# A change to a kernel

A Trainium2 kernel in Tile. Each change is traced through the code before it is run; then its result is given, and at the end why.

## The inputs

From the reference program:

~~~python
D_MODEL = 1024
BATCH = 1
SEQ = 512
DEPTH = 2
EPS = 1e-6
CONV_WIDTH = 3
A_HEADS = 8
A_HEAD_DIM = 64
A_WIDTH = A_HEADS * A_HEAD_DIM
POOL_WINDOWS = (2, 4, 8, 16)
B_GROUPS = len(POOL_WINDOWS)
B_GROUP_DIM = 128
B_WIDTH = B_GROUPS * B_GROUP_DIM
EVEN_IN = 3 * A_WIDTH + B_WIDTH
EVEN_MIX = A_WIDTH + B_WIDTH
CHUNK = 128
C_HEADS = 8
C_HEAD_DIM = 128
C_WIDTH = C_HEADS * C_HEAD_DIM
D_FF = 2816
N_EVEN = (DEPTH + 1) // 2
N_ODD = DEPTH // 2
kernel_name = "hybrid_conv_pool_sgu_trunk"
_drawn_inputs = setup_inputs
def setup_inputs(seed: int = 0) -> dict:
    key = jax.random.key(seed)
    ks = jax.random.split(key, 20)
    f32 = jnp.float32
    nrm = lambda k, shape, s: jax.random.normal(k, shape, f32) * s
    return {
        "x": nrm(ks[0], (BATCH, SEQ, D_MODEL), 1.0),
        "norm_mix": 1.0 + nrm(ks[1], (DEPTH, D_MODEL), 0.05),
        "norm_ffn": 1.0 + nrm(ks[2], (DEPTH, D_MODEL), 0.05),
        "final_norm": 1.0 + nrm(ks[3], (D_MODEL,), 0.05),
        "w_in_even": nrm(ks[4], (N_EVEN, D_MODEL, EVEN_IN), D_MODEL ** -0.5),
        "conv_a": nrm(ks[5], (N_EVEN, CONV_WIDTH, A_WIDTH), CONV_WIDTH ** -0.5),
        "w_pool": nrm(ks[6], (N_EVEN, B_GROUPS, B_GROUP_DIM, B_GROUP_DIM), B_GROUP_DIM ** -0.5),
        "pool_scale": 1.0 + nrm(ks[7], (N_EVEN, B_WIDTH), 0.1),
        "w_out_even": nrm(ks[8], (N_EVEN, EVEN_MIX, D_MODEL), EVEN_MIX ** -0.5),
        "w_in_odd": nrm(ks[9], (N_ODD, D_MODEL, 2 * C_WIDTH), D_MODEL ** -0.5),
        "sgu_norm": 1.0 + nrm(ks[10], (N_ODD, C_WIDTH), 0.05),
        "w_spatial": nrm(ks[11], (N_ODD, C_HEADS, CHUNK, CHUNK), CHUNK ** -0.5),
        "b_spatial": 1.0 + nrm(ks[12], (N_ODD, C_HEADS, CHUNK), 0.05),
        "w_out_odd": nrm(ks[13], (N_ODD, C_WIDTH, D_MODEL), C_WIDTH ** -0.5),
        "w_ffn_gate": nrm(ks[14], (DEPTH, D_MODEL, D_FF), D_MODEL ** -0.5),
        "w_ffn_up": nrm(ks[15], (DEPTH, D_MODEL, D_FF), D_MODEL ** -0.5),
        "conv_ffn": nrm(ks[16], (DEPTH, CONV_WIDTH, D_FF), CONV_WIDTH ** -0.5),
        "b_conv_ffn": nrm(ks[17], (DEPTH, D_FF), 0.02),
        "w_ffn_down": nrm(ks[18], (DEPTH, D_FF, D_MODEL), D_FF ** -0.5),
    }
def setup_inputs(seed=0):
    import zlib
    import numpy as np
    out = dict(_drawn_inputs(seed))
    spreads = {}
    factors = {'sgu_norm': 4.152, 'b_spatial': 2.868, 'b_conv_ffn': 5.152}
    for name, (base, spread) in spreads.items():
        noise = np.random.default_rng([zlib.crc32(name.encode()), seed]).standard_normal(out[name].shape)
        drawn = base * np.exp(spread * noise) if base else spread * noise
        out[name] = __import__('jax').numpy.asarray(drawn.astype(out[name].dtype))
    for name, factor in factors.items():
        out[name] = (out[name] * factor).astype(out[name].dtype)
    return out
~~~

## The kernel

This version passes the check below. Parts that the changes do not touch are left out, as marked.

~~~python
from contextlib import ExitStack
import concourse.bass as bass
import concourse.tile as tile
from concourse import mybir
from concourse._compat import with_exitstack
from concourse.masks import make_identity
F32 = mybir.dt.float32
F32R = mybir.dt.float32r
BF16 = mybir.dt.bfloat16
AF = mybir.ActivationFunctionType
ALU = mybir.AluOpType
PSUM = bass.MemoryType.PSUM
P = 128
D = 1024
S = 512
NK = D // P
NT = S // P
FF = 2816
NF = FF // P
EPS = 1e-6
WINDOWS = (2, 4, 8, 16)
PAD = 16
WARM = 8
LINE = 64
@with_exitstack
def tile_trunk(ctx: ExitStack, tc: tile.TileContext, x, norm_mix, norm_ffn, final_norm,
# ... lines 27 to 32 left out
    cp = ctx.enter_context(tc.tile_pool(name="cp", bufs=1))
    wp = ctx.enter_context(tc.tile_pool(name="wp", bufs=1))
    tp = ctx.enter_context(tc.tile_pool(name="tp", bufs=2))
    ps_mm = ctx.enter_context(tc.tile_pool(name="ps_mm", bufs=7, space=PSUM))
    ps_aux = ctx.enter_context(tc.tile_pool(name="ps_aux", bufs=1, space=PSUM))
    def mm_bank(name):
        return ps_mm.tile([P, 512], F32, tag="mm", name=name)
    def aux_bank(name):
        return ps_aux.tile([P, 512], F32, tag="aux", name=name)
    idle = tp.tile([P, 512], BF16, tag="rstd", name="idle")
# ... lines 43 to 46 left out
    ident = cp.tile([P, P], F32, name="ident")
    make_identity(nc, ident)
    small = cp.tile([P, LINE], F32, name="small")
    ones = small[:, :1]
    nc.gpsimd.memset(ones, 1.0)
    def params0():
        return params("0", [
            ("ca", conv_rows(conv_a[0]), 12), ("psc", rows_of(pool_scale[0]), 4),
            ("ffn", rows_of(norm_ffn[0]), NK), ("cf", conv_rows(conv_ffn[0]), 3 * NF),
            ("bf", rows_of(b_conv_ffn[0]), NF)])
    def params1():
        return params("1", [
            ("mix", rows_of(norm_mix[1]), NK), ("bsp", b_spatial[0], NK),
            ("ffn", rows_of(norm_ffn[1]), NK), ("cf", conv_rows(conv_ffn[1]), 3 * NF),
            ("bf", rows_of(b_conv_ffn[1]), NF)])
    inorder = tc.keep_in_program_order
    def behind(ins, first):
        if first is not None:
            tc.add_manual_dep(ins.ins, first.ins.name, mybir.DependencyInfo(
                mybir.DependencyClass.NoSync, mybir.DependencyReason.DATA), reason="order")
# ... lines 67 to 71 left out
    def params(layer, rows_, queue=nc.sync):
        rows = sum(n for _, _, n in rows_)
        pk = cp.tile([P, P], F32, tag="pk", bufs=1, name=f"pk{layer}")
        at, views = 0, {}
# ... lines 76 to 79 left out
        ps = aux_bank(f"prm_ps{layer}")
        nc.tensor.transpose(ps[:, :rows], pk[:rows, :], ident[:rows, :rows])
        sb = cp.tile([P, P], F32, tag="prm0" if layer == "0" else "prm1", name=f"prm{layer}")
        nc.vector.tensor_copy(sb[:, :rows], ps[:, :rows])
        def col(key, i):
            return sb[:, views[key] + i : views[key] + i + 1]
        return col
    def rows_of(ap):
        return ap.rearrange("(r p) -> r p", p=P)
    def conv_rows(ap):
        return ap.rearrange("w (r p) -> (w r) p", p=P)
    def fetch(src, a, b, name):
        raw = wp.tile([P, a, b], F32, tag="raw", bufs=4, name=f"raw_{name}")
        nc.sync.dma_start(raw, src)
        return raw, a, b, name
    def weights(src, a, b, name):
        return parts(*fetch(src, a, b, name))
    def summed(raw, a, b, name):
        hi = wp.tile([P, a, b], F32R, tag="whi", bufs=6, name=f"whi_{name}")
        lo = wp.tile([P, a, b], F32R, tag="wlo", bufs=6, name=f"wlo_{name}")
        nc.scalar.activation(lo, raw, AF.Copy, scale=-1.0)
        nc.gpsimd.dma_start(lo, raw, accum_op=ALU.add)
        nc.scalar.activation(hi, raw, AF.Copy)
        return hi, lo
    def parts(raw, a, b, name, after=(None, None)):
        hi = wp.tile([P, a, b], F32R, tag="whi", bufs=6, name=f"whi_{name}")
        lo = wp.tile([P, a, b], F32R, tag="wlo", bufs=6, name=f"wlo_{name}")
        behind(nc.scalar.activation(hi, raw, AF.Copy), after[1])
        behind(nc.vector.tensor_tensor(lo, raw, hi.bitcast(F32), ALU.subtract), after[0])
        return hi, lo
    def mm3(ps, lhs, rhs, start, stop):
        nc.tensor.matmul(ps, lhs[0], rhs[0], start=start, stop=False)
        nc.tensor.matmul(ps, lhs[0], rhs[1], start=False, stop=False)
        nc.tensor.matmul(ps, lhs[1], rhs[0], start=False, stop=stop)
    def group(name, outs, ks, lhs, rhs, tail, on_done, before=None, at_end=None):
        banks = {}
        head = max(0, len(ks) - tail)
        order = [(i, j) for i in range(head) for j in outs]
        order += [(i, j) for j in outs for i in range(head, len(ks))]
        at = -1
# ... lines 120 to 132 left out
    h = [cp.tile([P, S], F32, tag=f"h{k}", name=f"h{k}") for k in range(NK)]
    hg = [(cp.tile([P, S], F32R, name=f"hgh{k}"), cp.tile([P, S], F32R, name=f"hgl{k}"))
          for k in range(NK)]
    def hg_k(k):
        return hg[k][0], hg[k][1]
    class Norm:
        def __init__(self, name, gain):
            self.name, self.gain, self.n = name, gain, 0
            self.ssq = tp.tile([P, S], F32, tag="ssq", bufs=1, name=f"ssq_{name}")
        def add(self, k):
            g = self.gain(k)
            nc.scalar.activation(hg[k][0], h[k], AF.Copy, scale=g)
            nc.vector.scalar_tensor_tensor(hg[k][1], h[k], g, hg[k][0].bitcast(F32),
                                           op0=ALU.mult, op1=ALU.subtract)
            self.square(k)
        def square(self, k, order=lambda ins: ins):
            if self.n == 0:
                order(nc.scalar.activation(self.ssq, h[k], AF.Square))
            else:
                sq = tp.tile([P, S], F32, tag="sq", name=f"sq_{self.name}{k}")
                order(nc.scalar.activation(sq, h[k], AF.Square))
                nc.gpsimd.tensor_tensor(self.ssq, self.ssq, sq, ALU.add)
            self.n += 1
        def rstd_spread(self, order=lambda ins: ins):
            ps = aux_bank(f"ssr_{self.name}")
            for t in range(NT):
                order(nc.tensor.transpose(ps[:, t * P : (t + 1) * P],
                                          self.cols[:, t : t + 1].to_broadcast([P, P]), ident))
            r = tp.tile([P, S], F32, tag="rstd", name=f"rstd_{self.name}")
            nc.scalar.copy(r, ps)
            return r
        def rstd_cols(self, order=lambda ins: ins):
            ps = aux_bank(f"ssc_{self.name}")
            for t in range(NT):
                order(nc.tensor.matmul(ps[:, t : t + 1], self.ssq[:, t * P : (t + 1) * P],
                                       ones, start=True, stop=True))
            self.cols = inv_sqrt_cols(ps[:, :NT], NT, f"{self.name}c")
            return self.cols
    def work(key, n, name):
        if n == S:
            return tp.tile([P, S], F32, tag="sq", name=f"{key}_{name}")
        return tp.tile([P, LINE], F32, tag=key, bufs=1, name=f"{key}_{name}")[:, :n]
    def newton(ms, n, name, r):
        sd = work("sd", n, name)
        nc.scalar.activation(sd, ms, AF.Sqrt)
        nc.vector.reciprocal(r, sd)
        nc.vector.tensor_tensor(ms, ms, r, ALU.mult)
        nc.vector.scalar_tensor_tensor(ms, ms, -0.5, r, op0=ALU.mult, op1=ALU.mult)
    def inv_sqrt(r, ss, n, name):
        ms = work("ms", n, name)
        nc.vector.tensor_scalar(ms, ss, 1.0 / D, EPS, op0=ALU.mult, op1=ALU.add)
        newton(ms, n, name, r)
        nc.vector.scalar_tensor_tensor(r, ms, 1.5, r, op0=ALU.add, op1=ALU.mult)
    def inv_sqrt_cols(ss, n, name):
        r = tp.tile([P, LINE], F32, tag="rc", name=f"rc_{name}")[:, :n]
        inv_sqrt(r, ss, n, name)
        return r
    def split(pool, src, name, scale=1.0, tag="a", bufs=None):
        hi = pool.tile([P, S], F32R, tag=f"{tag}hi", bufs=bufs, name=f"{name}_hi")
        lo = pool.tile([P, S], F32R, tag=f"{tag}lo", bufs=bufs, name=f"{name}_lo")
        nc.scalar.activation(hi, src, AF.Copy, scale=scale)
        if isinstance(scale, float):
            nc.vector.tensor_tensor(lo, src, hi.bitcast(F32), ALU.subtract)
        else:
            nc.vector.scalar_tensor_tensor(lo, src, scale, hi.bitcast(F32),
                                           op0=ALU.mult, op1=ALU.subtract)
        return hi, lo
    def conv3(dst, src, w0, w1, w2):
        nc.vector.tensor_scalar_mul(dst, src[:, 0:S], w0)
        nc.vector.scalar_tensor_tensor(dst, src[:, 1 : S + 1], w1, dst, op0=ALU.mult, op1=ALU.add)
        nc.vector.scalar_tensor_tensor(dst, src[:, 2 : S + 2], w2, dst, op0=ALU.mult, op1=ALU.add)
    NPADDED = 3
    ROW = S + PAD
    rows3 = cp.tile([P, NPADDED * ROW + PAD], F32, name="rows3")
# ... lines 207 to 210 left out
    def padded_tile():
        turn[0] += 1
        return padded[turn[0] % NPADDED]
    def project(name, w, acts, ks, norm, before=None):
        for gi in range(2):
            c0 = gi * 512
# ... lines 217 to 223 left out
            def lhs(k, j):
                hi, lo, n = chunks[k]
                cs = slice(j * P, (j + 1) * P)
                return hi[:, n, cs], lo[:, n, cs]
            def done(j, ps):
                k = gi * 4 + j
                nc.vector.tensor_tensor(h[k], ps, h[k], ALU.add)
                if norm is not None:
                    norm.add(k)
            group(f"{name}{gi}", range(4), ks, lhs, lambda k, j: acts[k], 4, done,
                  before if gi == 0 else None)
    prm0 = prm1 = None
    def in_fetch(name, w, c0, k, n):
        return fetch(w[k * P : (k + n) * P, c0 : c0 + 512].rearrange("(k p) c -> p k c", p=P),
                     n, 512, f"{name}_{k}")
    def in_parts(chunks, k, raw, after=(None, None)):
        hi, lo = parts(*raw, after=after)
        for i in range(raw[1]):
            chunks[k + i] = hi[:, i, :], lo[:, i, :]
    def in_group(name, w, c0, lhs_is_weight, on_done, tail, chunks=None, before=None,
                 after=(None, None)):
        if chunks is None:
            chunks = {}
            for k in range(0, NK, 2):
                in_parts(chunks, k, in_fetch(name, w, c0, k, 2), after)
        def wt(k, j):
            cs = slice(j * P, (j + 1) * P)
            return chunks[k][0][:, cs], chunks[k][1][:, cs]
        def wt_wide(k, j):
            return chunks[k]
        def tokens(k, j):
            cs = slice(j * P, (j + 1) * P)
            return hg[k][0][:, cs], hg[k][1][:, cs]
        if lhs_is_weight:
            group(name, range(4), list(range(NK)), wt, lambda k, j: hg_k(k), tail, on_done, before)
        else:
            group(name, range(4), list(range(NK)), tokens, wt_wide, tail, on_done, before)
    def mixer0():
        nonlocal prm0
        w = w_in_even[0]
        with tc.tile_pool(name="m0", bufs=1) as mp:
# ... lines 265 to 268 left out
            def load(k, n):
                t = mp.tile([P, NT, n * P], F32, tag="four", bufs=5, name=f"xt{k}")
                nc.sync.dma_start(
                    t, x[:, k * P : (k + n) * P].rearrange("(t p) d -> p t d", p=P))
                for i in range(n):
                    xt[k + i] = t[:, :, i * P : (i + 1) * P]
                raws[k] = in_fetch("z", w, 1536, k, n)
            raws = {}
            fed = [None, None]
            def put_square(ins):
                fed[1] = inorder(ins)
            for k, n in ((0, 1), (1, 1), (2, 2), (4, 2)):
                load(k, n)
            def turn(k):
# ... lines 283 to 285 left out
                if k in raws:
                    raw, a, b, name = raws.pop(k)
                    hi = wp.tile([P, a, b], F32R, tag="whi", bufs=6, name=f"whi_{name}")
                    lo = wp.tile([P, a, b], F32R, tag="wlo", bufs=6, name=f"wlo_{name}")
# ... lines 290 to 305 left out
            def ahead(k):
                for i in (0, 1) if k == 0 else (k + 1,):
                    if i < NK:
                        turn(i)
            W = S + PAD
# ... lines 311 to 314 left out
            def z_copy(g, ps):
                zs[g] = mp.tile([P, S + LINE], F32, tag="z", bufs=2, name=f"z{g}")[:, :W]
                nc.gpsimd.memset(zs[g][:, :PAD], 0.0)
                nc.scalar.copy(zs[g][:, PAD:], ps)
            def z_done(g, ps):
                if g == 0:
                    norm.rstd_cols()
                elif g == 2:
                    rstd[0] = norm.rstd_spread()
                    z_pool(0)
                    z_pool(1)
                z_copy(g, ps)
                if g > 1:
                    z_pool(g)
            def z_pool(g):
# ... lines 330 to 332 left out
                while step < win:
                    s2 = mp.tile([P, S + LINE], F32, tag="zs", bufs=3, name=f"zs{g}_{step}")[:, :W]
# ... lines 335 to 338 left out
                pl = mp.tile([P, S], F32, tag="pl", bufs=2, name=f"pl{g}")
# ... lines 340 to 347 left out
            wpl = mp.tile([P, 4, P], F32, name="wpl")
            nc.sync.dma_start(wpl, w_pool[0].rearrange("g c d -> c g d"))
            wpl_hi = mp.tile([P, 4, P], F32R, name="wpl_hi")
            wpl_lo = mp.tile([P, 4, P], F32R, name="wpl_lo")
# ... lines 352 to 354 left out
            def c_done(j, ps):
                if j % 2 == 0:
                    ac["pair"] = mp.tile([P, 2, S], F32, tag="four", bufs=5, name=f"ac{j}")
                t = ac["pair"][:, j % 2, :]
                nc.vector.tensor_tensor(t, ps, rstd[0], ALU.mult)
                nc.gpsimd.tensor_tensor(t, t, rstd[0], ALU.mult)
                ac[j] = t
            in_group("ac", w, 512, True, c_done, 4, after=fed)
            cv = {}
            def v_done(j, ps):
                p = padded_tile()
                nc.vector.tensor_tensor(p[:, 2:], ps, ac[j], ALU.mult)
                if j % 2 == 0:
                    cv["pair"] = mp.tile([P, 2, S], F32, tag="four", bufs=5, name=f"cv{j}")
                t = cv["pair"][:, j % 2, :]
                conv3(t, p, *(prm0("ca", 4 * i + j) for i in range(3)))
                nc.gpsimd.tensor_tensor(t, t, rstd[0], ALU.mult)
                cv[j] = t
# ... lines 373 to 377 left out
            def b_done(j, ps):
                nc.vector.tensor_tensor(cv[j], ps, cv[j], ALU.mult)
                mix[j] = split(mp, cv[j], f"ya{j}", tag="mix", bufs=8)
            in_group("ab", w, 0, True, b_done, 4)
            nxt = Norm("f0", lambda k: prm0("ffn", k))
            project("oe", w_out_even[0], mix, [4, 5, 6, 7, 0, 1, 2, 3], nxt)
            return nxt
    PARTS = (((0, 2), 0, 2), ((4,), 2, 6), ((6, 8), 6, 10), ((10, 12), 10, 14),
             ((14, 16), 14, 18), ((18, 20), 18, 22))
    HALF = S // 2
    NP = NK // 2
    PAIRS = [k for i in range(NP) for k in (i, i + NP)]
    def ffn_weights(layer, f, order):
        cs = slice(f * P, (f + 2) * P)
        return {(key, half): fetch(
            (w_ffn_gate if key == "g" else w_ffn_up)[layer][half * 512 : (half + 1) * 512, cs]
            .rearrange("(k p) c -> p k c", p=P), 4, 256, f"{key}{layer}_{f}_{half}")
            for key, half in order}
    class Ffn:
        def __init__(self, layer, prm, norm, ap, sums):
            self.layer, self.prm, self.ap, self.acts = layer, prm, ap, {}
            self.norm, self.sums = norm, sums
            self.t23, self.t41 = {}, {}
            self.added = {"g": None, "u": None}
        def conv(self, t, ft):
            ap, prm, n = self.ap, self.prm, f"{self.layer}_{ft}"
            c = ap.tile([P, S], F32, tag="c", bufs=2, name=f"c{n}")
            nc.scalar.activation(c, t[:, 0:S], AF.Copy, scale=prm("cf", ft))
            for i in (1, 2):
                nc.vector.scalar_tensor_tensor(c, t[:, i : S + i], prm("cf", i * NF + ft), c,
                                               op0=ALU.mult, op1=ALU.add)
            return c
        def silu(self, c, ft):
            s = self.ap.tile([P, S], F32, tag="s", bufs=3, name=f"s{self.layer}_{ft}")
            nc.scalar.activation(s, c, AF.Silu, bias=self.prm("bf", ft))
            return s
        def act(self, ft, s):
            self.acts[ft] = split(self.ap, s, f"a{self.layer}_{ft}", tag="a", bufs=4)
        def pair_weights(self, f, order, by_dma=""):
            ch = {}
            for key, half in order:
                name = f"{key}{self.layer}_{f}_{half}"
                raw = wp.tile([P, 4, 2 * P], F32, tag="raw", bufs=4, name=f"raw_{name}")
                w = (w_ffn_gate if key == "g" else w_ffn_up)[self.layer][:, f * P : (f + 2) * P]
                w = w.rearrange("(h k p) c -> p h k c", h=2, p=P)
                for h_ in range(2):
                    nc.sync.dma_start(raw.rearrange("p (k h) c -> p h k c", h=2)[:, h_],
                                      w[:, h_, 2 * half : 2 * half + 2])
                ch[key, half] = (summed if key in by_dma else parts)(raw, 4, 2 * P, name)
            return ch
        def direct(self, f, normed, sets, ch, before=lambda i, j: None):
            layer = self.layer
            banks = {}
# ... lines 431 to 457 left out
        def normalize(self, kp):
            n, r = f"{self.layer}_{kp}", self.r
            x = self.ap.tile([P, 2, S], F32, tag="sum", bufs=3, name=f"x{n}")
            for i, k in enumerate((kp, kp + NP)):
                nc.vector.scalar_tensor_tensor(x[:, i, :], h[k], self.prm("ffn", k), r,
                                               op0=ALU.mult, op1=ALU.mult)
            def halves(dst, src):
                nc.scalar.activation(dst[0], src, AF.Copy)
                nc.vector.tensor_tensor(dst[1], src, dst[0].bitcast(F32), ALU.subtract)
            halves(hg[kp], x[:, 0, :])
            halves(hg[kp + NP], x[:, 1, :])
            b11, b12 = x[:, 0, :HALF], x[:, 0, HALF:]
            b21, b22 = x[:, 1, :HALF], x[:, 1, HALF:]
            t = self.ap.tile([P, 4, HALF], F32, tag="sum", bufs=3, name=f"t{n}")
            nc.vector.tensor_tensor(t[:, 1, :], b22, b12, ALU.subtract)
            nc.vector.tensor_tensor(t[:, 0, :], t[:, 1, :], b11, ALU.add)
            nc.vector.tensor_tensor(t[:, 3, :], b12, b11, ALU.subtract)
            nc.vector.tensor_tensor(t[:, 2, :], b21, t[:, 0, :], ALU.subtract)
            self.t23[kp] = self.sums(kp)
            t41 = self.ap.tile([P, 2, 2, HALF], F32R, name=f"t41_{n}")
            self.t41[kp] = t41[:, 0], t41[:, 1]
            for (hi, lo), src in ((self.t23[kp], t[:, :2, :]), (self.t41[kp], t[:, 2:, :])):
                if kp < 2:
                    halves((hi, lo), src)
                    continue
                nc.scalar.activation(lo, src, AF.Copy, scale=-1.0)
                nc.gpsimd.dma_start(lo, src, accum_op=ALU.add)
                nc.scalar.activation(hi, src, AF.Copy)
        def moving(self, product, kp):
            if product in (1, 2, 3):
                k = kp if product == 1 else kp + NP
                c = slice(HALF, S) if product == 3 else slice(0, HALF)
                return hg[k][0][:, c], hg[k][1][:, c]
            if product in (6, 7):
                return tuple(t[:, product - 6, :] for t in self.t23[kp])
            return tuple(t[:, {4: 0, 5: 1}[product], :] for t in self.t41[kp])
        BANK = {1: "a", 6: "a", 7: "a", 4: "a", 5: "e", 3: "e", 2: "b"}
        def multiply(self, banks, name, product, weights_):
            at = self.BANK[product]
            first = at not in banks
            if first:
                banks[at] = mm_bank(f"{name}{at}")
            ps = banks[at][:, :HALF]
            hi, lo = weights_
            for kp in range(NP):
                b_hi, b_lo = self.moving(product, kp)
                a_hi, a_lo = hi[:, kp, :], lo[:, kp, :]
                for l, r, end in ((a_hi, b_hi, False), (a_hi, b_lo, False),
                                  (a_lo, b_hi, kp == NP - 1)):
                    nc.tensor.matmul(ps, l, r, start=first, stop=end, skip_group_check=True)
                    first = False
            return ps
        def unit(self, name):
            return [wp.tile([P, 2, 4, P], F32R, tag=f"w{x}", bufs=6, name=f"w{x}_{name}")
                    for x in ("hi", "lo")]
        def halves(self, hi, lo, src):
            nc.scalar.activation(hi, src, AF.Copy)
            nc.vector.tensor_tensor(lo, src, hi.bitcast(F32), ALU.subtract)
        def both(self, f):
            layer, ap, n = self.layer, self.ap, f"{self.layer}_{f}"
            raws = ffn_weights(layer, f, [(key, half) for half in range(2) for key in "gu"])
            stat = {}
            def put(key, product, hi_lo, i):
                stat[key, product] = hi_lo[0][:, i], hi_lo[1][:, i]
            w = self.unit(f"a11_{n}")
# ... lines 523 to 525 left out
            for key in "gu":
                r0, r1 = raws[key, 0][0], raws[key, 1][0]
                s12, s34 = (ap.tile([P, 2, 4, P], F32, tag="sum", bufs=3, name=f"{x}{key}_{n}")
# ... lines 529 to 548 left out
            kept = ap.tile([P, 3, HALF], F32, tag="kept", bufs=1, name=f"kept{n}")
# ... lines 550 to 555 left out
            s, pending = {}, {}
            def after(key, product, ps):
                if (key, product) in dst:
                    nc.scalar.copy(dst[key, product], ps)
# ... lines 560 to 583 left out
            self.act(f, s[0])
        def hidden(self, f, before=lambda i, j: None):
            if f == 0:
                def first(i, j):
                    before(i, j)
                    if (i, j) == (1, 2):
                        self.norm.rstd_cols(inorder)
                    elif (i, j) == (2, 1):
                        self.r = self.norm.rstd_spread(inorder)
# ... lines 593 to 602 left out
    def ffn0(norm):
        nonlocal prm1
        with tc.tile_pool(name="f0", bufs=1) as ap:
            def sums(kp):
                return [ap.tile([P, 2, HALF], F32R, name=f"t23{i}_{kp}") for i in "hl"]
# ... lines 608 to 617 left out
    def mixer1(norm):
        w = w_in_odd[0]
        with tc.tile_pool(name="m1", bufs=1) as mp:
            g_bc = mp.tile([P, 1, D], F32, name="g_bc")
            nc.scalar.dma_start(g_bc, sgu_norm.rearrange("(o l) d -> o l d", o=1)
                                .to_broadcast([P, 1, D]))
            ws = mp.tile([P, NK, P], F32, tag="v", bufs=4, name="ws")
            nc.scalar.dma_start(ws, w_spatial[0].rearrange("h t s -> t h s"))
            nc.gpsimd.affine_select(out=ws, in_=ws, pattern=[[0, NK], [-1, P]],
                                    compare_op=ALU.is_ge, fill=0.0, base=0, channel_multiplier=1)
            wsT_hi = mp.tile([P, NK, P], F32R, name="wsT_hi")
            wsT_lo = mp.tile([P, NK, P], F32R, name="wsT_lo")
            def turn_spatial(k):
                if k not in (3, 4):
                    return
                q = k - 3
                ps = aux_bank(f"wst{q}")
                for i in range(4):
                    inorder(nc.tensor.transpose(ps[:, i * P : (i + 1) * P], ws[:, 4 * q + i, :],
                                                ident))
                hi = wsT_hi[:, 4 * q : 4 * q + 4, :]
                pv = ps.rearrange("p (h t) -> p h t", t=P)
                nc.scalar.activation(hi, pv, AF.Copy)
                nc.vector.tensor_tensor(wsT_lo[:, 4 * q : 4 * q + 4, :], pv, hi.bitcast(F32),
                                        ALU.subtract)
            rcol = []
            def r_of(t):
                if not rcol:
                    rcol.append(norm.rstd_cols())
                return rcol[0][:, t : t + 1]
            v = [mp.tile([P, D], F32, tag="v", bufs=4, name=f"v{t}") for t in range(NT)]
            ssv = mp.tile([P, 4, PAD], F32, name="ssv")[:, :, :NT]
            def v_done(half):
                def done(t, ps):
                    dst = v[t][:, half * 512 : (half + 1) * 512]
                    nc.scalar.activation(dst, ps, AF.Gelu, scale=r_of(t))
                    sq = tp.tile([P, S], F32, tag="sq", name=f"sqv{half}_{t}")
                    nc.scalar.activation(sq, dst, AF.Square, accum_out=ssv[:, half, t : t + 1])
                return done
            in_group("v0", w, 1024, False, v_done(0), 2, before=turn_spatial)
            in_group("v1", w, 1536, False, v_done(1), 4)
            nc.vector.tensor_tensor(ssv[:, 0, :], ssv[:, 0, :], ssv[:, 1, :], ALU.add)
            rv = inv_sqrt_cols(ssv[:, 0, :], NT, "v")
            vn = []
            for half in range(2):
                hi = mp.tile([P, NT, S], F32R, tag="vn", bufs=4, name=f"vnh{half}")
                lo = mp.tile([P, NT, S], F32R, tag="vn", bufs=4, name=f"vnl{half}")
                for t in range(NT):
                    src = v[t][:, half * 512 : (half + 1) * 512]
                    nc.scalar.activation(hi[:, t, :], src, AF.Copy, scale=rv[:, t : t + 1])
                    nc.vector.scalar_tensor_tensor(lo[:, t, :], src, rv[:, t : t + 1],
                                                   hi[:, t, :].bitcast(F32),
                                                   op0=ALU.mult, op1=ALU.subtract)
                vn.append((hi, lo))
            u, gt, mix = {}, {}, {}
            def u_done(half):
                u[half] = mp.tile([P, NT, S], F32, tag="u", bufs=2, name=f"u{half}")
                def done(t, ps):
                    nc.scalar.activation(u[half][:, t, :], ps, AF.Gelu, scale=r_of(t))
                return done
            def by_chunk(ap):
                return ap.rearrange("p (n c) -> p n c", c=P)
            def spatial(j):
                ps = mm_bank(f"sp{j}")
                cs = slice(j % 4 * P, (j % 4 + 1) * P)
                mm3(ps, (wsT_hi[:, j, :], wsT_lo[:, j, :]),
                    (vn[j // 4][0][:, :, cs], vn[j // 4][1][:, :, cs]), True, True)
                if j % 2 == 0:
                    gt["pair"] = mp.tile([P, 2, S], F32, tag="v", bufs=4, name=f"gt{j}")
                g = by_chunk(gt["pair"][:, j % 2, :])
                nc.vector.tensor_tensor(
                    g, by_chunk(ps),
                    g_bc[:, :, j * P : (j + 1) * P].to_broadcast([P, NT, P]), ALU.mult)
                gt[j] = g
            def gated(j):
                nc.vector.scalar_tensor_tensor(
                    gt[j], gt[j], prm1("bsp", j), u[j // 4][:, :, j % 4 * P : (j % 4 + 1) * P],
                    op0=ALU.add, op1=ALU.mult)
            def turned(j):
                half, i = j // 4, j % 4
                if i == 0:
                    mix["t", half] = [mp.tile([P, 4, S], F32R, tag="vn", bufs=4,
                                              name=f"mx{half}_{n}") for n in range(2)]
                ps = mm_bank(f"mT{j}")
                for t in range(NT):
                    nc.tensor.transpose(ps[:, t * P : (t + 1) * P], gt[j][:, t, :], ident)
                hi, lo = (x[:, i, :] for x in mix["t", half])
                nc.scalar.activation(hi, ps, AF.Copy)
                nc.vector.tensor_tensor(lo, ps, hi.bitcast(F32), ALU.subtract)
                mix[j] = hi, lo
            in_group("u0", w, 0, False, u_done(0), 4)
            for j in range(NK):
                spatial(j)
                if j < 4:
                    gated(j)
            def first_half(k):
                if 2 <= k < 6:
                    turned(k - 2)
            in_group("u1", w, 512, False, u_done(1), 4, before=first_half)
            for j in range(4, 8):
                gated(j)
            def second_half(k):
                if 1 <= k < 4:
                    for j in ((4,), (5,), (6, 7))[k - 1]:
                        turned(j)
            nxt = Norm("f1", lambda k: prm1("ffn", k))
            project("oo", w_out_odd[0], mix, list(range(NK)), nxt, before=second_half)
            return nxt
    def ffn1(norm):
        with tc.tile_pool(name="f1", bufs=1) as ap:
            def sums(kp):
                return [cp.tile([P, 2, HALF], F32R, tag=f"h{k}", name=f"t23_{k}")
                        for k in (kp, kp + NP)]
            ffn = Ffn(1, prm1, norm, ap, sums)
            acts = ffn.acts
            y = [ap.tile([P, D], F32, name=f"y{t}") for t in range(NT)]
            ssf = ap.tile([P, NT, PAD], F32, name="ssf")[:, :, :2]
            def turn_residual(t, half):
                ps = mm_bank(f"hT{t}_{half}")
                for i in range(4):
                    nc.tensor.transpose(ps[:, i * P : (i + 1) * P],
                                        h[half * 4 + i][:, t * P : (t + 1) * P], ident)
                nc.scalar.copy(y[t][:, half * 512 : (half + 1) * 512], ps)
            def before(i, j):
                if i < 2:
                    turn_residual(j, i)
            for groups, a, b in PARTS:
# ... lines 745 to 747 left out
                if last:
                    fin = wp.tile([P, D], F32, tag="raw", bufs=4, name="fin")
# ... lines 750 to 757 left out
                def lhs(ft, j):
                    ts_ = slice((j // 2) * P, (j // 2 + 1) * P)
                    return acts[ft][0][:, ts_], acts[ft][1][:, ts_]
                def rhs(ft, j):
                    c = slice((j % 2) * 512, (j % 2 + 1) * 512)
                    return ch[ft][0][:, 0, c], ch[ft][1][:, 0, c]
                yf = {}
                def done(j, ps):
                    t, half = j // 2, j % 2
                    dst = y[t][:, half * 512 : (half + 1) * 512]
                    nc.vector.tensor_tensor(dst, ps, dst, ALU.add)
                    if not last:
                        return
                    sq = tp.tile([P, S], F32, tag="sq", name=f"sqf{j}")
                    ss = ssf[:, t, half : half + 1]
                    nc.scalar.activation(sq, dst, AF.Square, accum_out=ss)
                    yf[half] = ap.tile([P, S], F32, tag="s", bufs=3, name=f"yf{j}")
                    nc.vector.tensor_tensor(yf[half], dst, fin[:, half * 512 : (half + 1) * 512],
                                            ALU.mult)
                    if half == 0:
                        nc.vector.tensor_scalar(ss, ss, 1.0 / D, EPS, op0=ALU.mult, op1=ALU.add)
                        return
                    ms = ssf[:, t, 0:1]
                    nc.vector.scalar_tensor_tensor(ms, ss, 1.0 / D, ms, op0=ALU.mult, op1=ALU.add)
                    r = tp.tile([P, LINE], F32, tag="rc", name=f"rc_fin{t}")[:, :1]
                    sd = work("sd", 1, f"fin{t}")
                    nc.scalar.activation(sd, ms, AF.Sqrt)
                    nc.vector.reciprocal(r, sd)
                    nc.vector.scalar_tensor_tensor(ms, ms, r, r, op0=ALU.mult, op1=ALU.mult)
                    nc.vector.tensor_scalar(ms, ms, -0.5, 1.5, op0=ALU.mult, op1=ALU.add)
                    nc.vector.tensor_tensor(r, r, ms, ALU.mult)
                    lo, hi = (y[t][:, c * 512 : (c + 1) * 512] for c in range(2))
                    nc.vector.tensor_scalar(lo, yf[0], r, None, op0=ALU.mult)
                    nc.scalar.activation(hi, yf[1], AF.Copy, scale=r)
                    nc.sync.dma_start(out[t * P : (t + 1) * P, :512], lo)
                    nc.scalar.dma_start(out[t * P : (t + 1) * P, 512:], hi)
                group8(f"dn{a}", list(range(a, b)), lhs, rhs, 4, done)
    def group8(name, ks, lhs, rhs, tail, on_done):
        banks = {}
        head = max(0, len(ks) - tail)
        order = [(i, j) for i in range(head) for j in range(8)]
        order += [(i, j) for j in range(8) for i in range(head, len(ks))]
        for i, j in order:
            if j not in banks:
                banks[j] = mm_bank(f"{name}_{j}") if j < 7 else aux_bank(f"{name}_{j}")
            mm3(banks[j], lhs(ks[i], j), rhs(ks[i], j), i == 0, i == len(ks) - 1)
            if i == len(ks) - 1:
                on_done(j, banks[j])
# ... lines 806 to 809 left out
_INS = ["x", "norm_mix", "norm_ffn", "final_norm", "w_in_even", "conv_a", "w_pool", "pool_scale",
        "w_out_even", "w_in_odd", "sgu_norm", "w_spatial", "b_spatial", "w_out_odd", "w_ffn_gate",
        "w_ffn_up", "conv_ffn", "b_conv_ffn", "w_ffn_down"]
_OUTS = [((1, 512, 1024), "float32")]
def kernel(**inputs):
# ... lines 815 to 821 left out
    for name in _INS:
        a = _np.ascontiguousarray(inputs[name])
        arrays[f"in_{name}_dram"] = a
        args.append(nc.dram_tensor(f"in_{name}_dram", a.shape, _mybir.dt.from_np(a.dtype),
                                   kind="ExternalInput").ap())
    for i, (shape, dtype) in enumerate(_OUTS):
        dt = _mybir.dt.from_np(_np.dtype(dtype))
        args.append(nc.dram_tensor(f"out_{i}_dram", shape, dt, kind="ExternalOutput").ap())
# ... lines 830 to 834 left out
~~~

## The check

Each version is built for the chip and then run in the instruction-level simulator with its race detector on. The run must end, and the outputs must be finite and agree with the reference within bounds. A version can fail by a data race, a semaphore race, a deadlock, NaN or inf, wrong values, a read of memory that it has not written, or a refusal by the build. The simulator fills memory that was never written with NaN and refuses most reads of bytes that still belong to an earlier tile. Tile gives a tile its slot at its first write; tiles of one tag take their slots in the order in which the code first writes them, while other ready work may be reordered; a deadlock over slots is found when the kernel is built.

## Change 1, to the kernel above

~~~diff
--- before.py
+++ after.py
@@ -387,6 +387,20 @@
     HALF = S // 2
     NP = NK // 2
     PAIRS = [k for i in range(NP) for k in (i, i + NP)]
+    BANK = {1: "a", 6: "a", 7: "a", 4: "a", 5: "e", 3: "e", 2: "b"}
+    def multiply(banks, name, product, left, right):
+        at = BANK[product]
+        first = at not in banks
+        if first:
+            banks[at] = mm_bank(f"{name}{at}")
+        ps = banks[at][:, :HALF]
+        for kp in range(NP):
+            (a_hi, a_lo), (b_hi, b_lo) = left(kp), right(kp)
+            for l, r, end in ((a_hi, b_hi, False), (a_hi, b_lo, False),
+                              (a_lo, b_hi, kp == NP - 1)):
+                nc.tensor.matmul(ps, l, r, start=first, stop=end, skip_group_check=True)
+                first = False
+        return ps
     def ffn_weights(layer, f, order):
         cs = slice(f * P, (f + 2) * P)
         return {(key, half): fetch(
@@ -491,22 +505,10 @@
             if product in (6, 7):
                 return tuple(t[:, product - 6, :] for t in self.t23[kp])
             return tuple(t[:, {4: 0, 5: 1}[product], :] for t in self.t41[kp])
-        BANK = {1: "a", 6: "a", 7: "a", 4: "a", 5: "e", 3: "e", 2: "b"}
         def multiply(self, banks, name, product, weights_):
-            at = self.BANK[product]
-            first = at not in banks
-            if first:
-                banks[at] = mm_bank(f"{name}{at}")
-            ps = banks[at][:, :HALF]
             hi, lo = weights_
-            for kp in range(NP):
-                b_hi, b_lo = self.moving(product, kp)
-                a_hi, a_lo = hi[:, kp, :], lo[:, kp, :]
-                for l, r, end in ((a_hi, b_hi, False), (a_hi, b_lo, False),
-                                  (a_lo, b_hi, kp == NP - 1)):
-                    nc.tensor.matmul(ps, l, r, start=first, stop=end, skip_group_check=True)
-                    first = False
-            return ps
+            return multiply(banks, name, product, lambda kp: (hi[:, kp, :], lo[:, kp, :]),
+                            lambda kp: self.moving(product, kp))
         def unit(self, name):
             return [wp.tile([P, 2, 4, P], F32R, tag=f"w{x}", bufs=6, name=f"w{x}_{name}")
                     for x in ("hi", "lo")]
@@ -621,45 +623,143 @@
             g_bc = mp.tile([P, 1, D], F32, name="g_bc")
             nc.scalar.dma_start(g_bc, sgu_norm.rearrange("(o l) d -> o l d", o=1)
                                 .to_broadcast([P, 1, D]))
-            ws = mp.tile([P, NK, P], F32, tag="v", bufs=4, name="ws")
-            nc.scalar.dma_start(ws, w_spatial[0].rearrange("h t s -> t h s"))
-            nc.gpsimd.affine_select(out=ws, in_=ws, pattern=[[0, NK], [-1, P]],
-                                    compare_op=ALU.is_ge, fill=0.0, base=0, channel_multiplier=1)
-            wsT_hi = mp.tile([P, NK, P], F32R, name="wsT_hi")
-            wsT_lo = mp.tile([P, NK, P], F32R, name="wsT_lo")
-            def turn_spatial(k):
-                if k not in (3, 4):
-                    return
-                q = k - 3
-                ps = aux_bank(f"wst{q}")
-                for i in range(4):
-                    inorder(nc.tensor.transpose(ps[:, i * P : (i + 1) * P], ws[:, 4 * q + i, :],
-                                                ident))
-                hi = wsT_hi[:, 4 * q : 4 * q + 4, :]
-                pv = ps.rearrange("p (h t) -> p h t", t=P)
-                nc.scalar.activation(hi, pv, AF.Copy)
-                nc.vector.tensor_tensor(wsT_lo[:, 4 * q : 4 * q + 4, :], pv, hi.bitcast(F32),
-                                        ALU.subtract)
-            rcol = []
-            def r_of(t):
-                if not rcol:
-                    rcol.append(norm.rstd_cols())
-                return rcol[0][:, t : t + 1]
+            chunks = {}
+            for kp in range(NP):
+                raw = wp.tile([P, 2, 512], F32, tag="raw", bufs=4, name=f"raw_v0_{kp}")
+                nc.sync.dma_start(raw, w[:, 1024:1536].rearrange(
+                    "(h k p) c -> p h k c", h=2, p=P)[:, :, kp])
+                hi, lo = parts(raw, 2, 512, f"v0_{kp}")
+                chunks[kp], chunks[kp + NP] = (hi[:, 0], lo[:, 0]), (hi[:, 1], lo[:, 1])
+            banks = {}
+            r = None
+            head = NK - 2
+            for i, j in ([(i, j) for i in range(head) for j in range(NT)]
+                         + [(i, j) for j in range(NT) for i in range(head, NK)]):
+                if (i, j) == (1, 2):
+                    norm.rstd_cols(inorder)
+                elif (i, j) == (2, 2):
+                    r = norm.rstd_spread(inorder)
+                k, cs = PAIRS[i], slice(j * P, (j + 1) * P)
+                if j not in banks:
+                    banks[j] = mm_bank(f"v0_{j}")
+                mm3(banks[j], (hg[k][0][:, cs], hg[k][1][:, cs]), chunks[k], i == 0, i == NK - 1)
+            work2 = [mp.tile([P, 2, S], F32, tag="v", bufs=4, name=f"nx{i}") for i in range(4)]
+            both = mp.tile([P, 4, S], F32, tag="u", bufs=2, name="nx4")
+            work2 += [both[:, :2], both[:, 2:]] * 2
             v = [mp.tile([P, D], F32, tag="v", bufs=4, name=f"v{t}") for t in range(NT)]
             ssv = mp.tile([P, 4, PAD], F32, name="ssv")[:, :, :NT]
-            def v_done(half):
-                def done(t, ps):
-                    dst = v[t][:, half * 512 : (half + 1) * 512]
-                    nc.scalar.activation(dst, ps, AF.Gelu, scale=r_of(t))
-                    sq = tp.tile([P, S], F32, tag="sq", name=f"sqv{half}_{t}")
-                    nc.scalar.activation(sq, dst, AF.Square, accum_out=ssv[:, half, t : t + 1])
-                return done
-            in_group("v0", w, 1024, False, v_done(0), 2, before=turn_spatial)
-            in_group("v1", w, 1536, False, v_done(1), 4)
+            def v_square(half, t):
+                sq = tp.tile([P, S], F32, tag="sq", name=f"sqv{half}_{t}")
+                nc.scalar.activation(sq, v[t][:, half * 512 : (half + 1) * 512], AF.Square,
+                                     accum_out=ssv[:, half, t : t + 1])
+            sums = [[mp.tile([P, 2, 4, HALF], F32R, name=f"s{q}_{n}", **where)
+                     for n, where in enumerate(at)]
+                    for q, at in enumerate(((dict(tag="vn", bufs=4),) * 2,
+                                            (dict(tag="u", bufs=2), dict(tag="ws", bufs=1))))]
+            def halves(dst, src):
+                nc.scalar.activation(dst[0], src, AF.Copy)
+                nc.vector.tensor_tensor(dst[1], src, dst[0].bitcast(F32), ALU.subtract)
+            def normalize(kp):
+                x, t = work2[2 * kp], work2[2 * kp + 1]
+                for i, k in enumerate((kp, kp + NP)):
+                    nc.vector.scalar_tensor_tensor(x[:, i, :], h[k], prm1("mix", k), r,
+                                                   op0=ALU.mult, op1=ALU.mult)
+                halves(hg[kp], x[:, 0, :])
+                halves(hg[kp + NP], x[:, 1, :])
+                t = t.rearrange("p a (b c) -> p (a b) c", b=2)
+                a11, a21 = x[:, 0, :HALF], x[:, 0, HALF:]
+                a12, a22 = x[:, 1, :HALF], x[:, 1, HALF:]
+                nc.vector.tensor_tensor(t[:, 0, :], a21, a22, ALU.add)
+                nc.vector.tensor_tensor(t[:, 1, :], t[:, 0, :], a11, ALU.subtract)
+                nc.vector.tensor_tensor(t[:, 2, :], a11, a21, ALU.subtract)
+                nc.vector.tensor_tensor(t[:, 3, :], a12, t[:, 1, :], ALU.subtract)
+                hi, lo = (x[:, kp % 2] for x in sums[kp // 2])
+                if kp >= 2:
+                    halves((hi, lo), t)
+                    return
+                nc.scalar.activation(lo, t, AF.Copy, scale=-1.0)
+                nc.gpsimd.dma_start(lo, t, accum_op=ALU.add)
+                nc.scalar.activation(hi, t, AF.Copy)
+            SUM = {5: 0, 6: 1, 7: 2, 3: 3}
+            def tokens(product, i):
+                def at(kp):
+                    if product in SUM:
+                        cs = slice(i * P, (i + 1) * P)
+                        return tuple(x[:, kp % 2, SUM[product], cs] for x in sums[kp // 2])
+                    k = kp if product == 1 else kp + NP
+                    cs = slice((i + 2 * (product == 4)) * P, (i + 2 * (product == 4) + 1) * P)
+                    return hg[k][0][:, cs], hg[k][1][:, cs]
+                return at
+            class InProducts:
+                def __init__(self, name, c0, first=None):
+                    self.name, self.stat, self.first = name, {}, first
+                    self.raw = {}
+                    for i, j in ((0, 0), (1, 0), (0, 1), (1, 1)):
+                        self.raw[i, j] = fetch(
+                            w[i * 512 : (i + 1) * 512, c0 + j * HALF : c0 + (j + 1) * HALF]
+                            .rearrange("(k p) c -> p k c", p=P), 4, HALF, f"{name}_{i}{j}")
+                def plain(self):
+                    self.put(1, parts, (0, 0))
+                    self.put(2, summed, (1, 0))
+                def put(self, product, how, at):
+                    raw, a, b, name = self.raw[at]
+                    self.stat[product] = how(raw, a, b, f"{name}_{product}")
+                def rest(self):
+                    b11, b21, b12, b22 = (self.raw[at][0] for at in
+                                          ((0, 0), (1, 0), (0, 1), (1, 1)))
+                    behind(nc.vector.tensor_tensor(b12, b12, b11, ALU.subtract), self.first)
+                    self.put(5, parts, (0, 1))
+                    nc.vector.tensor_tensor(b12, b22, b12, ALU.subtract)
+                    self.put(6, parts, (0, 1))
+                    nc.vector.tensor_tensor(b11, b12, b11, ALU.subtract)
+                    self.put(7, parts, (0, 0))
+                    nc.vector.tensor_tensor(b21, b21, b12, ALU.subtract)
+                    self.put(4, parts, (1, 0))
+                    self.put(3, parts, (1, 1))
+                def run(self, out_, done):
+                    banks = ({}, {})
+                    e = {}
+                    for i, product in ((0, 1), (1, 1), (0, 2), (1, 2), (0, 6), (1, 6), (0, 5),
+                                       (0, 7), (1, 5), (1, 7), (0, 4), (0, 3), (1, 4), (1, 3)):
+                        hi, lo = self.stat[product]
+                        ps = multiply(banks[i], f"{self.name}_{i}", product, tokens(product, i),
+                                      lambda kp: (hi[:, kp, :], lo[:, kp, :]))
+                        c = {1: (0, 0), 2: (0, 0), 6: (0, 1), 3: (0, 1), 7: (1, 1), 5: (1, 1),
+                             4: (1, 0)}[product]
+                        dst = out_(i + 2 * c[0])[:, c[1] * HALF : (c[1] + 1) * HALF]
+                        if product in (1, 6):
+                            nc.scalar.copy(dst, ps)
+                        elif product == 5:
+                            e[i] = ps
+                        elif product == 7:
+                            nc.scalar.copy(dst, ps)
+                            self.last = nc.vector.tensor_tensor(dst, e[i], dst, ALU.add)
+                            nc.scalar.activation(dst, dst, AF.Gelu)
+                        elif product == 4:
+                            nc.scalar.activation(dst, ps, AF.Gelu)
+                            done(i + 2)
+                        else:
+                            nc.vector.tensor_tensor(dst, ps, dst, ALU.add)
+                        if product == 3:
+                            row = out_(i)
+                            nc.scalar.activation(row, row, AF.Gelu)
+                            done(i)
+            v1 = InProducts("v1", 1536)
+            v1.plain()
+            for kp in range(NP):
+                normalize(kp)
+            for t in range(NT):
+                nc.scalar.activation(v[t][:, :512], banks[t], AF.Gelu,
+                                     scale=norm.cols[:, t : t + 1])
+                v_square(0, t)
+            v1.rest()
+            v1.run(lambda t: v[t][:, 512:], lambda t: v_square(1, t))
+            u0 = InProducts("u0", 0, v1.last)
+            u0.plain()
             nc.vector.tensor_tensor(ssv[:, 0, :], ssv[:, 0, :], ssv[:, 1, :], ALU.add)
             rv = inv_sqrt_cols(ssv[:, 0, :], NT, "v")
             vn = []
-            for half in range(2):
+            def v_normed(half):
                 hi = mp.tile([P, NT, S], F32R, tag="vn", bufs=4, name=f"vnh{half}")
                 lo = mp.tile([P, NT, S], F32R, tag="vn", bufs=4, name=f"vnl{half}")
                 for t in range(NT):
@@ -669,12 +769,8 @@
                                                    hi[:, t, :].bitcast(F32),
                                                    op0=ALU.mult, op1=ALU.subtract)
                 vn.append((hi, lo))
+            v_normed(0)
             u, gt, mix = {}, {}, {}
-            def u_done(half):
-                u[half] = mp.tile([P, NT, S], F32, tag="u", bufs=2, name=f"u{half}")
-                def done(t, ps):
-                    nc.scalar.activation(u[half][:, t, :], ps, AF.Gelu, scale=r_of(t))
-                return done
             def by_chunk(ap):
                 return ap.rearrange("p (n c) -> p n c", c=P)
             def spatial(j):
@@ -705,15 +801,41 @@
                 nc.scalar.activation(hi, ps, AF.Copy)
                 nc.vector.tensor_tensor(lo, ps, hi.bitcast(F32), ALU.subtract)
                 mix[j] = hi, lo
-            in_group("u0", w, 0, False, u_done(0), 4)
-            for j in range(NK):
-                spatial(j)
-                if j < 4:
-                    gated(j)
-            def first_half(k):
-                if 2 <= k < 6:
-                    turned(k - 2)
-            in_group("u1", w, 512, False, u_done(1), 4, before=first_half)
+            u[0] = mp.tile([P, NT, S], F32, tag="u", bufs=2, name="u0")
+            u0.rest()
+            u0.run(lambda t: u[0][:, t, :], lambda t: None)
+            v_normed(1)
+            ws = wp.tile([P, NK, P], F32, tag="raw", bufs=4, name="ws")
+            nc.scalar.dma_start(ws, w_spatial[0].rearrange("h t s -> t h s"))
+            nc.gpsimd.affine_select(out=ws, in_=ws, pattern=[[0, NK], [-1, P]],
+                                    compare_op=ALU.is_ge, fill=0.0, base=0, channel_multiplier=1)
+            wsT = mp.tile([P, 2, NK, P], F32R, tag="ws", bufs=1, name="wsT")
+            wsT_hi, wsT_lo = wsT[:, 0], wsT[:, 1]
+            def turn_spatial(q):
+                ps = aux_bank(f"wst{q}")
+                for i in range(4):
+                    inorder(nc.tensor.transpose(ps[:, i * P : (i + 1) * P], ws[:, 4 * q + i, :],
+                                                ident))
+                hi = wsT_hi[:, 4 * q : 4 * q + 4, :]
+                pv = ps.rearrange("p (h t) -> p h t", t=P)
+                nc.scalar.activation(hi, pv, AF.Copy)
+                nc.vector.tensor_tensor(wsT_lo[:, 4 * q : 4 * q + 4, :], pv, hi.bitcast(F32),
+                                        ALU.subtract)
+            def along(k):
+                if k in (1, 2):
+                    turn_spatial(k - 1)
+                elif k == 4:
+                    for j in range(4):
+                        spatial(j)
+                        gated(j)
+                elif k in (6, 7):
+                    for j in (0, 1) if k == 6 else (2, 3):
+                        turned(j)
+                        spatial(j + 4)
+            def u1_done(t, ps):
+                nc.scalar.activation(u[1][:, t, :], ps, AF.Gelu)
+            u[1] = mp.tile([P, NT, S], F32, tag="u", bufs=2, name="u1")
+            in_group("u1", w, 512, False, u1_done, 4, before=along)
             for j in range(4, 8):
                 gated(j)
             def second_half(k):
~~~

### Trace

1. Hunks in order.
 - `BANK` and the body of `multiply` move out of `Ffn`. The method passes two operand callbacks.
 - In `mixer1`, the `ws`/`wsT` setup, `r_of` and the two v groups go. v0 is written out inline over `PAIRS`. `work2` (tags "v", "u"), `sums` ("vn", "u", "ws"), `normalize`, `tokens` and `InProducts` (raw, whi, wlo, mm banks) are added.
 - `v_normed` becomes a function and `u_done` goes.
 - u0 runs through `InProducts`. `ws` moves to "raw", `wsT` to "ws", and `along` drives u1.

2. Shared `multiply`. Inside the method the bare name resolves to the enclosing function, since class scope is not searched. For Ffn, left is still the weights and right is `moving`, with the same three passes and flags. Could anything still read `self.BANK`? The bodies of `both` and `direct` are partly left out; no printed line does.

3. Inline v0. `"(h k p) c -> p h k c"[:, :, kp]` gives [P,2,512], the raw shape. `hi[:, 0]` is chunk kp and `hi[:, 1]` is kp+4. `PAIRS` is 0,4,1,5,2,6,3,7 and head is 6, so (1,2) and (2,2) are both reached. `self.cols` is set by `rstd_cols` before `rstd_spread` reads it, and `r` before `normalize`. The single aux bank passes from cols to spread once it has been evacuated. The ssq inputs depend only on earlier work.

4. `normalize`: who else uses hg? v0 reads the unnormalized hg and scales by `norm.cols` in its Gelu. `halves(hg[kp], ...)` overwrites it later, and Tile orders that after the v0 matmuls. Everything after (v1, u0, u1) reads normalized hg and drops the scale, including `u1_done`. `h` is only read. The gain `prm1("mix", k)` exists in `params1`.

5. Indices of `work2`: nx0..nx3 are 0..3, and the two halves of nx4 are 4,5 and again 6,7. kp=0 uses 0,1; kp=2 uses 4,5; kp=3 uses 6,7, the same bytes as kp=2, ordered as write after read. `t` becomes [P,4,256], matching `x[:, kp % 2]` of a [P,2,4,256] sum. The generator's `x` has its own scope.

6. Algebra. a11 is k half 0 with tokens half 0; a21 is tokens half 1; a12 and a22 use k half 1. Sums: t0=a21+a22, t1=t0-a11, t2=a11-a21, t3=a12-t1. `SUM` maps 5,6,7,3 to these in order. Weights: b12 becomes T1=b12-b11 (5), then T2=b22-T1 (6); b11 becomes T2-b11=b22-b12 (7); b21 becomes b21-T2 (4); b22 is used as is (3). Products 1 and 2 take b11 and b21 in `plain`, traced before they are overwritten, the DMA read included.
 - C11 = P1+P2; C12 = P1+P6+P5+P3; C21 = P1+P6+P7+P4; C22 = P1+P6+P7+P5. With T2 expanded, product 4's negated weight sum makes its term an addition, as coded.

7. Run by hand for i=0. Product 1 starts bank a, copied to dst(0,0). Product 2 in bank b adds to that. Product 6 accumulates in a (start False), copied to dst(0,1). Product 5 starts e. Product 7 makes a = P1+P6+P7; it is copied to dst(1,1), e is added, then Gelu. Product 4 in a gives C21, Gelu, `done(2)`. Product 3 adds to e, so e = P5+P3; dst(0,1) gets it, and the row Gelu covers both halves, then `done(0)`. Does product 3 reach e before the read of P5 alone? That read is traced at 7, and Tile orders the later matmul behind it. The Trainium skill's PSUM page allows a synchronised read of a partial sum inside a group, and each start is the only one in its bank. The vector add takes one PSUM input.

8. Rows: tokens i is 0,1 for products 1 and 2; product 4 shifts by 2. Output rows i and i+2 cover 0..3, each with one `done`, so each `ssv[:, 1, t]` is written once. Shapes are 128 tokens by 256 columns.

9. PSUM slots, 7 in "mm". v0 takes 4 and v1 needs 6. v1_0a, v1_1a and v1_0b fit at once; v1_1b needs a v0 bank, freed by a Gelu traced before `rest` and `run`. That Gelu writes `v[t]`, which needs an nx slot, free after `normalize`, which needs no v1 matmul. No cycle.

10. whi/wlo, 6 slots. v0 uses 4 and v1 products 1, 2 use the rest. `rest` writes 5,6,7,4 into v0's slots; product 3 waits for product 1. Can product 1 finish while ScalarE waits there? Its weights, tokens and two banks all come from earlier instructions, and no ScalarE copy stands between its i=0 and i=1. So the slot frees. u0.plain follows v1's run, whose matmuls free the next slots.

11. raw, 4 slots: v0's four, v1's four, u0's four, `ws`, u1's four. u0's release comes from `u0.rest`, traced before the `ws` DMA. If u1's fourth raw had to follow `ws`, the `along` transposes at k=1,2 read `ws` before the last chunks are needed. `behind` points from u0's first subtraction back to `v1.last`, an earlier VectorE instruction.

12. mp tags.
 - "v": nx0..3, v0..3, then four gt pairs, after `v_normed(1)` has read v.
 - "u": nx4, s1_0, u0 (after normalize(3)), u1 (after u0.run).
 - "ws": s1_1, then `wsT`, written after u0.run.
 - "vn": s0 pair, vn[0] pair, vn[1] pair after u0.run, mx0 after spatial(3), mx1 after spatial(7).
 
 Space: `wsT` was 4+4 KiB and tag "ws" is 8 KiB; the other tag sizes are unchanged.

13. `along`: transposes at k=1,2, spatial and gated 0..3 at 4, turned 0..3 and spatial 4..7 at 6,7, then gated 4..7. Every gt is gated before it is turned. u1 holds four banks and three remain; each spatial or turned bank is evacuated without u1. How `group` calls `before` in the tail is left out; a call once per k is what these uses fit.

14. Weighing: no fault found. The riskiest access is bank e, read with P5 alone and later accumulated by product 3; `self.last = nc.vector.tensor_tensor(dst, e[i], dst, ALU.add)`, traced before product 3, closes it. Residual risk lies in unseen `group`, an unseen `self.BANK` use, and rounding from the added sums. The forecast is a pass.

Verdict before the run: it passes the check (chance of passing: 82 in 100).

### Result

The version passed the check. It also gave the right result on a Trainium2 chip.

## Why change 1 passed

A near version deadlocked:

~~~text
DeadlockException: Deadlock detected!
Tile nx0_4967 (needed by I-5010, InstTensorScalarPtr from kernel.py::665) is waiting for a slot of tag 'v' of pool 'm1' (bufs=4); all of that tag's slots are held by v0_4972, v1_4973, v2_4974, v3_4975.
Tile whi_v1_11_3_5080 (needed by I-5082, InstActivation from kernel.py::107) is waiting for a slot of tag 'whi' of pool 'wp' (bufs=6); all of that tag's slots are held by whi_v1_00_1_5001, whi_v1_00_7_5071, whi_v1_01_5_5061, whi_v1_01_6_5066, whi_v1_10_2_5005, whi_v1_10_4_5076.
[cut]
~~~

From that version to this one:

~~~diff
--- before.py
+++ after.py
@@ -745,12 +745,12 @@
                             nc.scalar.activation(row, row, AF.Gelu)
                             done(i)
+            v1 = InProducts("v1", 1536)
+            v1.plain()
+            for kp in range(NP):
+                normalize(kp)
             for t in range(NT):
                 nc.scalar.activation(v[t][:, :512], banks[t], AF.Gelu,
                                      scale=norm.cols[:, t : t + 1])
                 v_square(0, t)
-            v1 = InProducts("v1", 1536)
-            v1.plain()
-            for kp in range(NP):
-                normalize(kp)
             v1.rest()
             v1.run(lambda t: v[t][:, 512:], lambda t: v_square(1, t))
~~~

The order of first writes to tag `v` (`bufs=4`) is the delicate place. nx0 to nx3 and v0 to v3 share its four slots, and slots go in code order of first writes.

Here `normalize(kp)` runs for every kp before the Gelus that write `v[t][:, :512]`. nx0 to nx3 therefore get the slots. `normalize` needs `h`, `r` and completed v0 matmuls, but no v tile and no v1 product, so each nx slot comes free and v0 to v3 follow.

The near version traced the Gelu loop first. Its message shows v0 to v3 holding all four slots while nx0 waits. Those tiles are held until `v_normed` has read them, which follows `v1.run`. That run reads hg and `sums`, which `normalize` writes, so the circle closes. The second line is likely a consequence: product 3's `whi` needs a slot, the six are held by v1's products 1, 2, 4, 5, 6 and 7, and product 1's matmuls need normalized hg.

The deciding rule is the stated slot rule, a slot at first write in code order within a tag; the message and the code agree with it. In the kernel before the change, `ws` was v's only predecessor in the tag and needed no v tile. The near version gave no program, so nothing of it ran on a chip; this version was right there.

The trace in hindsight. Step 9 decided it: the Gelu "needs an nx slot, free after `normalize`, which needs no v1 matmul"; step 12 lists nx0..3 before v0..3. Step 14 ranked bank e as riskiest, where the near run points to tag `v`.

Step 10 is false in "no ScalarE copy stands between its i=0 and i=1": `nc.scalar.copy(dst, ps)` is traced after product 1 of i=0. Product 1 of i=1 goes on because it has its own bank, v1_1a, and does not need that copy. Its list of six `whi` holders matches the message.

Steps 2 and 13 rested on left-out `both`, `direct` and `group`; the pass settles these doubts and the rounding for the test's inputs.

To carry over. When new temporaries share a full tag with longer-lived tiles, list the tag's first writes in code order and check that, where all of that tag's slots are held, the holders' releases do not all depend on work that needs a later tile of that tag still waiting for a slot.
